# A change to a kernel

A Trainium2 kernel in raw Bass. Each change is traced through the code before it is run; then its result is given, and at the end why.

## The inputs

From the reference program:

~~~python
D_MODEL = 2048
BATCH = 1
SEQ = 256
DEPTH = 1
HEAD_DIM = 128
BRANCH_W = D_MODEL // 2
N_BRANCH = 3
NSA_HEADS = BRANCH_W // HEAD_DIM
NSA_KV_HEADS = NSA_HEADS // 4
NSA_GROUP = NSA_HEADS // NSA_KV_HEADS
CMP_BLOCK = 32
CMP_STRIDE = 16
SEL_BLOCK = 64
SEL_TOPK = 16
WINDOW = 512
Q_BLOCK = 128
SEL_QCHUNK = 16
SB_HEADS = BRANCH_W // HEAD_DIM
HG_DK = 128
HG_DV = 128
HG_HEADS = BRANCH_W // HG_DV
HG_CHUNK = 64
D_FF = 256 * ((8 * D_MODEL // 3 + 255) // 256)
CONV_W = 3
REL_BUCKETS = 32
REL_MAX_DIST = 128
EPS = 1e-6
NEG = -1e30
TINY = 1e-30
NSA_Q = NSA_HEADS * HEAD_DIM
NSA_KV = NSA_KV_HEADS * HEAD_DIM
NSA_GATE = 3 * NSA_HEADS
SB_W = SB_HEADS * HEAD_DIM
HG_KW = HG_HEADS * HG_DK
HG_VW = HG_HEADS * HG_DV
SPLIT_SIZES = (NSA_Q,) + (NSA_KV,) * 6 + (NSA_GATE,) + (SB_W,) * 3 + (HG_KW, HG_KW, HG_VW, HG_VW, N_BRANCH * D_MODEL)
IN_COLS = sum(SPLIT_SIZES)
N_HEADS = 4
BRANCH_WIDTH = N_HEADS * HEAD_DIM
N_BRANCHES = 4
DIFF_DIM = HEAD_DIM // 2
IDX_HEADS = 16
def setup_inputs(seed=0):
    out = dict(first_inputs(seed))
    for name, value in second_inputs(seed + 1).items():
        if name != "x":
            out[name + "_2"] = value
    return out
def setup_inputs(seed=0):
    import zlib
    import numpy as np
    out = dict(_drawn_inputs(seed))
    spreads = {}
    factors = {'norm_attn': 3.96,
     'nsa_q_gain': 8.0,
     'nsa_k_gain': 8.0,
     'cmp_pos': 8.0,
     'rel_bias': 7.347,
     'hg_norm_gain': 8.0,
     'norm_ffn': 4.158,
     'conv_b': 4.206,
     'diff_lq1_2': 64.0,
     'diff_lk1_2': 6.183,
     'diff_lq2_2': 42.048,
     'diff_lk2_2': 31.096,
     'diff_subln_w_2': 42.788,
     'norm_w_2': 3.713,
     'fox_b_f_2': 8.0}
    for name, (base, spread) in spreads.items():
        noise = np.random.default_rng([zlib.crc32(name.encode()), seed]).standard_normal(out[name].shape)
        drawn = base * np.exp(spread * noise) if base else spread * noise
        out[name] = jnp.asarray(drawn.astype(out[name].dtype))
    for name, factor in factors.items():
        out[name] = (out[name] * factor).astype(out[name].dtype)
    return out
~~~

## The kernel

This version passes the check below. Parts that the changes do not touch are left out, as marked.

~~~python
from contextlib import ExitStack
import math
import concourse.bass as bass
import numpy as np
from concourse import mybir
F32 = mybir.dt.float32
F32R = mybir.dt.float32r
I32 = mybir.dt.int32
ALU = mybir.AluOpType
ACT = mybir.ActivationFunctionType
AX = mybir.AxisListType.X
T = 256
P = 128
D = 2048
KT = D // P
HEADS = 8
KV = 2
# ... lines 18 to 31 left out
RING = 4
# ... lines 33 to 39 left out
BLK = BT * P
N_NSA = 21
N_SB = 24
N_SB1 = 8
N_HG = 32
N_CW = 4
WOVEN = (0, 1, 0, 0, 1, 0)
N_G = 16
N_Y = 8
N_O = 16
N_UP = 2 * FT
N_DN = FT
N_B = 57
N_Z = 16
N_Y2 = 4
# ... lines 55 to 58 left out
B_HG = B_SB2 + N_SB - N_SB1
B_G = B_HG + N_HG
B_G0 = B_G + 2 * N_G
B_Y = B_G0 + N_G
B_O = B_Y + 3 * N_Y
B_UP = B_O + N_O
B_DN = B_UP + N_UP
B_B = B_DN + N_DN
B_Z = B_B + N_B
B_G2 = B_Z + N_Z
# ... lines 69 to 76 stand in the diff
        if g <= n < g + 4:
            return g
    return None
def plain_end(n, end):
    return min([g for g in V_GROUPS if g > n] + [end])
def use(n):
    v = 2 * sum(n >= g + 4 for g in V_GROUPS)
    if n < B_WOVEN + len(WOVEN):
        return n - v - WOVEN[:max(0, n - B_WOVEN)].count(0)
    if n <= B_DN:
        return n - v - N_CW
    return n - v - N_CW - N_DN - max(0, min(n - B_Y2, 4 * N_Y2))
# ... lines 89 to 116 left out
BK = 66
def build(nc, wstream, xT_d, const_d, vec_d, tab_d, hot_d, out):
    bias_d = nc.dram_tensor("bias_scratch", (N_BROW, P, PITCH), F32, kind="Internal").ap()
# ... lines 120 to 126 stand in the diff
        o_raw = base
        o_hi = o_raw + RING * BLK * 4
        o_hh = o_hi + RING * BLK * 4
# ... lines 130 to 132 left out
        top = [o_small]
        def at(name, shape, offset, dt=F32):
            return nc.alloc_sbuf_tensor_at(name, shape, dt, offset=offset)
        def small(name, cols, dt=F32):
            t = at(name, [P, cols], top[0], dt)
            top[0] += (cols * 4 + 31) // 32 * 32
            return t
        raw = [at(f"raw{i}", [P, BLK], o_raw + i * BLK * 4) for i in range(RING)]
        whi = [at(f"whi{i}", [P, BLK], o_hi + i * BLK * 4, F32R) for i in range(RING)]
        wlo = [at(f"wlo{i}", [P, BLK], o_raw + i * BLK * 4, F32R) for i in range(RING)]
        HX = at("HX", [P, 2 * KT, T], o_hh, F32R)
        HH, HL = HX[:, 0:KT, :], HX[:, KT:2 * KT, :]
        XR = at("XR", [P, KT, T], o_hh)
        A = at("arena", [P, 92, T], o_ar)
        SCR = at("scratch", [P, KT * T], o_ar + 76 * TILE)
        XT = at("XT", [P, KT, T], o_ar + 76 * TILE)
        GL = at("GL", [P, KT * T], o_hl)
# ... lines 150 to 164 left out
        ACTX = at("ACTX", [P, 2, FT, T], o_ar, F32R)
        ACTH, ACTL = ACTX[:, 0, :, :], ACTX[:, 1, :, :]
        cbuf = at("cbuf", [P, 2, 2, T], o_ar + 88 * TILE)
        YH = at("YH", [P, 16, T], o_ar + 40 * TILE, F32R)
        YL = at("YL", [P, 16, T], o_ar + 58 * TILE, F32R)
# ... lines 170 to 177 left out
        cst = small("cst", N_CONST)
        vec = small("vec", N_VEC)
        negge = small("negge", P, F32R)
        ones_r = small("ones_r", P, F32R)
# ... lines 182 to 194 stand in the diff
        lsf = small("lsf", 5 * 8)
# ... lines 196 to 203 stand in the diff
            return cst[:, c:c + n]
        ones, ident = ones_r[:, :].bitcast(F32), C(C_ID)
        gps = [ctx.enter_context(nc.psum_tensor(f"gemm{i}", [P, 512], F32)) for i in range(2)]
        M = ctx.enter_context(nc.psum_tensor("mix", [P, 6, 512], F32))
# ... lines 208 to 211 left out
        def early_bank(r, j):
            if r == 0:
                return gps[j % 8][:, :] if j % 8 < 2 else M[:, (1, 2, 3, 4, 0, 5)[j % 8 - 2], :]
            return gps[(use((0, B_UP, B_B)[r]) + j) % 2][:, :] if j % 6 < 2 else M[:, j % 6 - 1, :]
        def y_banks(u):
# ... lines 217 to 222 stand in the diff
 sq_ready sq_sum acc_ready xg_ready xg_h xg_l f_taps hp_ready rstd_ready ss_ready ln_ready fin_out hh_ready h_ready
 fin_sq warm_zero hi_ready lo_ready hi_piece lo_piece x_high x_low gemm_done evac_done
 act_step dve_step g0_sig
 nsa_qk blk_f blk_h blk_l gelu_act gelu_dve
 cmp_ready cmp_mm v_half gexp gate_ready
 bias_in0 bias_in1
# ... lines 229 to 235 stand in the diff
 y_f y_h y_l out_done
 att_s att_logit att_max att_exp att_p att_pt att_ptc att_o att_out
 head_sq sum_hi head_ss head_rstd""".split()
# ... lines 239 to 244 stand in the diff
        raw_in = [ctx.enter_context(nc.semaphore(f"raw_in{i}")) for i in range(RING)]
        bias_in = [s["bias_in0"], s["bias_in1"]]
        class Step:
            def __init__(self, eng, sem):
                self.eng, self.sem, self.n, self.it, self.per = eng, sem, 0, 0, 0
            def mark(self, ins):
                ins.then_inc(self.sem, 1)
                self.n += 1
                return ins
            def hold(self):
                self.eng.wait_ge(self.sem, self.n + self.it * self.per)
# ... lines 256 to 258 left out
        def blocks(eng, n0, count, body, step=None, per=0):
            loops = count // RING
            if loops > 1:
                with eng.Fori(0, loops) as it:
                    if step:
                        step.it, step.per = it, per * RING
                        began = step.n
                    for j in range(RING):
                        body(it * RING + (n0 + j), (n0 + j) % RING, it + (n0 + j) // RING, it * RING + j, j)
                    if step:
                        assert step.n - began == per * RING, (step.n - began, per)
                if step:
                    step.it, step.per = 0, 0
                    step.n = began + per * RING * loops
                done = loops * RING
            else:
                done = 0
            for j in range(done, count):
                body(n0 + j, (n0 + j) % RING, (n0 + j) // RING, j, j)
# ... lines 278 to 292 left out
        def pick(view, i):
            if isinstance(i, int):
                return view[i]
            return view[bass.ds(i, 1), :, :].rearrange("o p t -> (o p) t")
# ... lines 297 to 337 left out
        MG2, tmp2 = tiles(16, 32), (tiles(32, 36), tiles(36, 40))
        block = ctx.enter_context(nc.Block())
        @block.sync
        def _(sp):
            def load(n, slot):
                g = group_of(n) if isinstance(n, int) else None
                if g is None:
                    sp.dma_start(raw[slot][:, :], pick(wstream, stream_index(n))).then_inc(raw_in[slot], 16)
                    return
                four, to = fourth(n - g), raw[slot][:, :].rearrange("p (c x) -> p c x", c=4)
                if g == B_V0:
                    sp.dma_start(to[:, 0:2, :], wstream[g - 2:g, :, four].rearrange("c p x -> p c x")).then_inc(v0_sem(slot), 16)
                    src, to = wstream[g + 2:g + 4, :, four].rearrange("c p x -> p c x"), to[:, 2:4, :]
                else:
                    src = wstream[g:g + 4, :, four].rearrange("c p x -> p c x")
                sp.dma_start(to, src).then_inc(raw_in[slot], 16)
            def reload(n, slot, turn, i, j):
                sp.wait_ge(s["gemm_done"], n + 1)
                load(n + RING, slot)
            def reloads(a, b):
                while a < b:
                    n = 4 if group_of(a + RING) else plain_end(a + RING, b + RING) - RING - a
# ... lines 360 to 371 stand in the diff
                sp.dma_start(raw[n][:, fourth(k)], wstream[n][:, fourth(k)]).then_inc(piece_sem(n, k), 16)
            load_x(0, 2, x_in[0])
            sp.dma_start(vec[:, 0:V_QG], vec_d[:, 0:V_QG]).then_inc(s["gains_in"], 16)
# ... lines 375 to 383 left out
            sp.dma_start(raw[3][:, 0:1024], wstream[3][:, 0:1024]).then_inc(half_in, 16)
            sp.dma_start(raw[3][:, 1024:2048], wstream[3][:, 1024:2048]).then_inc(raw_in[3], 16)
            blocks(sp, 0, RING, reload)
            sp.dma_start(vec[:, V_QG:], vec_d[:, V_QG:]).then_inc(s["const_in"], 16)
            sp.dma_start(cst[:, C_ID:], const_d[:, C_ID:]).then_inc(s["const_in"], 16)
            for n in range(RING, 3 * RING):
                reload(n, n % RING, n // RING, 0, 0)
            reloads(3 * RING, B_WOVEN - RING)
# ... lines 392 to 401 stand in the diff
                             ).then_inc(s["out_done"], 16)
            sp.wait_ge(s["out_done"], (len(OUT_AT) - 1) * 16)
        @block.gpsimd
        def _(pool):
# ... lines 406 to 418 left out
                pool.dma_start(btile[i % 2][:, 0:T], flat[:, 127:127 + T]).then_inc(bias_in[i % 2], 16)
                pool.dma_start(btile[i % 2][:, T:SEG], flat[:, 255:255 + P]).then_inc(bias_in[i % 2], 16)
# ... lines 421 to 428 stand in the diff
                return slice(4 * k, 4 * k + 4)
            for h in range(HEADS):
# ... lines 431 to 433 left out
            for r in range(4):
                pool.wait_ge(gate_out[r], 8 * 16)
# ... lines 436 to 438 left out
            for k in range(4):
                beside(B_Y + N_Y + k)
                if k == 0:
                    pool.wait_ge(s["evac_done"], use(B_Y + N_Y))
                gates_back(1, SCR[:, :], k)
            for k in range(4):
                beside(B_Y + 2 * N_Y + k)
                pool.dma_start(XT1[:, quarter(k), :], xT_d[:, quarter(k), :]).then_inc(s["x_back"], 16)
            for k in range(4):
                pool.wait_ge(s["evac_done"], use(B_O + 4 * k + 4))
                pool.dma_start(x1_d[:, quarter(k), :], XT1[:, quarter(k), :]).then_inc(s["x_saved"], 16)
            pool.wait_ge(s["x_saved"], 64)
            for k in range(4):
                beside(B_DN + k)
                pool.dma_start(XR[:, quarter(k), :], x1_d[:, quarter(k), :]).then_inc(s["x_back"], 16)
# ... lines 454 to 462 left out
            for k in range(3 * HEADS2):
# ... lines 464 to 466 left out
                elif k == 1:
                    pool.wait_ge(s["evac_done"], use(B_Z))
# ... lines 469 to 473 left out
            pool.wait_ge(s["y_f"], 4)
            for i in range(-7, 4 * N_Y2 - 2):
# ... lines 476 to 483 stand in the diff
                    pool.dma_start(XT2[:, quarter(k), :], x2_d[:, quarter(k), :]).then_inc(s["x2_back"], 16)
            pool.wait_ge(s["x2_back"], 64)
        @block.tensor
        def _(pe):
            def mm3(ps, w, mh, ml, slot, first, last, **kw):
                pe.matmul(ps, whi[slot][:, w], mh, start=first, stop=False, **kw)
                pe.matmul(ps, whi[slot][:, w], ml, start=False, stop=False, **kw)
                return pe.matmul(ps, wlo[slot][:, w], mh, start=False, stop=last, **kw)
            def mm2(bank, w, mh, mx, slot, first, last):
                def high():
                    return pe.matmul(bank.rearrange("p (c t) -> p c t", c=2), whi[slot][:, w], mx, start=first, stop=last)
                def low():
                    return pe.matmul(bank[:, 0:T], wlo[slot][:, w], mh, start=False, stop=False)
# ... lines 497 to 501 left out
            def cols(t):
                return slice(t * P, (t + 1) * P)
# ... lines 504 to 518 left out
            def project(n0, count, mh, ml, fresh=None):
                u0 = use(n0)
                def body(n, slot, turn, i, j):
                    pe.wait_ge(s["lo_ready"], n + 1)
                    u, bank = u0 + i, (u0 + j) % 2
                    if not (isinstance(u, int) and u < 2):
                        pe.wait_ge(s["evac_done"], u - 1)
                    for q in range(4 if fresh else 1):
                        ks = range(4 * q, 4 * q + 4) if fresh else range(KT)
                        if fresh:
                            pe.wait_ge(fresh[0], fresh[1] + q + 1)
                        ins = group(gps[bank][:, :], ks, KT, cols, mh, ml, slot)
                    ins.then_inc(s["gemm_done"], 1)
                blocks(pe, n0, count, body)
            def values(n, fresh=None):
                g, slot = group_of(n), n % RING
                b, u = n - g, use(g)
                wh = whi[slot][:, :].rearrange("p (c k f) -> p k c f", c=4, k=4)
                wl = wlo[slot][:, :].rearrange("p (c k f) -> p k c f", c=4, k=4)
# ... lines 538 to 547 stand in the diff
                        if t and B_HG < g < B_G:
                            if k == 0:
                                pe.wait_ge(s["xv"], b // 2 + 1)
                            xh, xl = XV[kk // 8][0][:, kk % 8, :], XV[kk // 8][1][:, kk % 8, :]
# ... lines 552 to 558 stand in the diff
                u0 = use(n0)
                def body(n, slot, turn, i, j):
                    pe.wait_ge(s["lo_ready"], n + 1)
                    pe.wait_ge(s["evac_done"], u0 + i - 1)
                    for c in range(2):
                        ins = group(y_banks(u0 + j)[:, c, :], range(8), 8, lambda k: cols(c * 8 + k), lambda k: x[:, k, :],
# ... lines 565 to 571 stand in the diff
                    pe.wait_ge(sem, count)
                    for b in range(2):
                        if k0 == 0:
                            pe.wait_ge(s["lo_ready"], n0 + b + 1)
                            pe.wait_ge(s["evac_done"], free or u0 + b - 1)
                        ins = group(gps[(u0 + b) % 2][:, :], range(k0, k1), KT, cols, mh, mx, (n0 + b) % RING)
                        if k1 == KT:
# ... lines 579 to 584 stand in the diff
            def xk(k):
                return HX[:, k::KT, :]
            def ux(r, k):
                return UX[r][:, k::U_STEP[r], :]
            at = [0]
            def advance(count, fresh=None):
                while count:
# ... lines 592 to 594 left out
                    else:
                        n = min(count, plain_end(at[0], N_BLOCKS) - at[0])
# ... lines 597 to 599 left out
            def norm_sums(r):
                bank = sums[r]
# ... lines 602 to 624 left out
            def turn(ps, src, n=P, p0=0):
                return pe.transpose(ps, src, ident[p0:p0 + n, p0:p0 + n])
# ... lines 627 to 820 left out
            def down(c, kk, k, slot, low, first=False, last=False):
                one = isinstance(k, int)
                if low:
                    mh = ACTH[:, k, :] if one else ACTH[:, bass.ds(k, 1), :].rearrange("p o t -> p (o t)")
                    return pe.matmul(down_bank(c)[:, 0:T], wlo[slot][:, cols(kk * 8 + c)], mh, start=False, stop=False)
                mx = ACTX[:, :, k, :] if one else ACTX[:, :, bass.ds(k, 1), :].rearrange("p a o t -> p a (o t)")
# ... lines 827 to 836 left out
            for half in range(2):
                n0 = B_DN + half * (N_DN // 2)
# ... lines 839 to 915 left out
            def scores(i):
                kind, h = i // HEADS2, i % HEADS2
# ... lines 918 to 926 left out
            for i in range(4 * HEADS2):
                kind, h = i // HEADS2, i % HEADS2
# ... lines 929 to 934 left out
                turn(M[:, 2, T:SEG], e[:, P:T]).then_inc(s["att_pt"], 1)
# ... lines 936 to 947 left out
                pt = SCR[:, 3072:3072 + SEG]
                v = A[:, b0 + 8 + h, :]
# ... lines 950 to 955 stand in the diff
                    pe.wait_ge(s["y_l"], 4 if i else 1)
# ... lines 957 to 969 stand in the diff
            n = N_BLOCKS - 1
            pe.wait_ge(s["lo_ready"], n + 1)
            for k in range(KT):
                ins = mm3(M[:, 0, 0:T], cols(k), HH[:, k, :], HL[:, k, :], n % RING, k == 0, k == KT - 1)
            ins.then_inc(s["gemm_done"], 1)
# ... lines 975 to 981 left out
        def _(act):
            me = Step(act, s["act_step"])
            f = act.activation
            def split(n, slot, turn):
                if isinstance(n, int) and group_of(n) == B_V0:
                    act.wait_ge(v0_sem(slot), 32)
                act.wait_ge(raw_in[slot], (turn + 1) * 16)
                f(whi[slot][:, :], raw[slot][:, :], ACT.Copy).then_inc(s["hi_ready"], 1)
# ... lines 990 to 994 left out
            def plain(n0, count, take=None):
                def body(n, slot, turn, i, j):
                    ahead(n, slot, turn)
                    if take:
                        take(n, (use(n0) + j) % 2, i, j, turn - (n0 + j) // RING)
                blocks(act, n0, count if n0 + count < N_BLOCKS else count - AHEAD, body)
                if n0 + count >= N_BLOCKS:
                    for j in range(count - AHEAD, count):
                        body(n0 + j, (n0 + j) % RING, (n0 + j) // RING, j, j)
            def to_scratch(began):
                def take(n, bank, i, j, it):
                    c = i + began
                    act.wait_ge(s["evac_done"], c + (use(B_G0) + 1))
                    d = SCR[:, c * T:(c + 1) * T] if isinstance(i, int) else SCR[:, bass.ds(c * T, T)]
                    f(d, d, ACT.Sigmoid).then_inc(s["g0_sig"], 1)
# ... lines 1010 to 1012 left out
            def advance(count):
                while count:
                    first, end, take = [x for x in stages if x[0] <= at[0] < x[1]][0]
# ... lines 1016 to 1210 left out
            f(tiles(36, 44), tiles(36, 44), ACT.Exp, scale=-0.5).then_inc(s["head_rstd"], 1)
            def operand(n):
                if n == 1:
                    act.wait_ge(s["o_l"], 1)
                if n == 2:
                    act.wait_ge(s["gemm_done"], B_Y + N_Y)
                o = (0, 20, 44)[n]
                f(OH[n % 2][:, :, :], A[:, o:o + 8, :], ACT.Copy).then_inc(s["o_h"], 1)
            def gate(n, g, chunks):
                for k in chunks:
                    act.wait_ge(gate_in[n % 3], 64 * (n // 3) + 16 * (k + 1))
                    f(g[:, k * 1024:(k + 1) * 1024], g[:, k * 1024:(k + 1) * 1024], ACT.Sigmoid).then_inc(s["g_sig"], 1)
# ... lines 1223 to 1228 stand in the diff
            advance(1)
            operand(1)
            advance(B_Y - at[0])
            def second(m):
                if 2 <= m < N_Y + 2:
                    act.wait_ge(s["evac_done"], use(B_Y) + m - 1)
                elif m >= N_Y + 2:
                    act.wait_ge(s["y_done"], m - N_Y - 1)
                u = use(B_Y + m)
                act.wait_ge(s["gemm_done"], B_Y + m + 1)
                f(tiles(68 + 2 * (u % 2), 70 + 2 * (u % 2)).rearrange("p (c t) -> p c t", c=2), y_banks(u)[:, :, T:2 * T], ACT.Copy
                  ).then_inc(s["y_second"], 1)
# ... lines 1241 to 1265 left out
            def conv(n, bank, i, j):
# ... lines 1267 to 1274 left out
                if j % 2:
                    pair = half(i, j)
# ... lines 1277 to 1280 left out
            def hi(pair, b):
                act.wait_ge(s["f_act"], pair + 1)
                dst = ACTH[:, pair, :] if isinstance(pair, int) else ACTH[:, bass.ds(pair, 1), :].rearrange("p o t -> p (o t)")
# ... lines 1284 to 1352 left out
            for i in range(4 * HEADS2):
# ... lines 1354 to 1372 left out
                if i == 3 * HEADS2:
                    y_high(3)
                    act.wait_ge(s["head_ss"], 4)
                    f(SCR[:, 0:1024], M[:, 4:6, :].rearrange("p a b -> p (a b)"), ACT.Sqrt,
                      bias=cst[:, C_EPS:C_EPS + 1], scale=1.0 / P).then_inc(s["head_rstd"], 1)
# ... lines 1378 to 1380 left out
            advance(B_Y2 - 2 - at[0])
            gate(2, SCR, (0, 1))
            advance(1)
            gate(2, SCR, (2, 3))
            advance(1)
            plain(B_Y2, N_Y2)
            for i in range(N_Y2, 4 * N_Y2):
                n, k = i // N_Y2, i % N_Y2
# ... lines 1389 to 1399 stand in the diff
                f(rstd[:, token_half(h)], M[:, 4 + h, 0:P], ACT.Sqrt, bias=cst[:, C_EPS:C_EPS + 1], scale=1.0 / D
                  ).then_inc(s["ln_ready"], 1)
        @block.vector
        def _(dve):
            me = Step(dve, s["dve_step"])
            tt, ts, stt = dve.tensor_tensor, dve.tensor_scalar, dve.scalar_tensor_tensor
            def split(n, slot, turn):
                dve.wait_ge(s["hi_ready"], n + 1)
                if isinstance(n, int) and n == N_NSA - 1:
                    w = whi[slot][:, :].rearrange("p (k c) -> p k c", c=P)
                    r = raw[slot][:, :].rearrange("p (k c) -> p k c", c=P)
                    tt(w[:, :, 32:56], r[:, :, 0:24], w[:, :, 0:24].bitcast(F32), ALU.subtract).then_inc(s["lo_ready"], 1)
                    return
                tt(wlo[slot][:, :], raw[slot][:, :], whi[slot][:, :].bitcast(F32), ALU.subtract).then_inc(s["lo_ready"], 1)
# ... lines 1414 to 1419 left out
            def plain(n0, count, u0=0, take=None, per=0):
                def body(n, slot, turn, i, j):
                    if take:
                        loop[0] = turn - (n0 + j) // RING
                        take(n, u0, i, j)
                    ahead(n, slot, turn)
                blocks(dve, n0, count if n0 + count < N_BLOCKS else count - AHEAD, body, me, per)
                if n0 + count >= N_BLOCKS:
                    for j in range(count - AHEAD, count):
                        body(n0 + j, (n0 + j) % RING, (n0 + j) // RING, j, j)
            at = [0]
            def join(dst, bank):
                return dve.tensor_reduce(dst, halves(bank), AX, ALU.add)
            def to_arena(dst0):
                def take(n, u0, i, j):
                    dve.wait_ge(s["gemm_done"], n + 1)
                    join(tile(i + dst0), gps[(u0 + j) % 2][:, :]).then_inc(s["evac_done"], 1)
                return take
            def woven(n, u0, i, j):
                k = n - B_WOVEN
                if WOVEN[k]:
                    dve.wait_ge(s["gemm_done"], n + 1)
                    join(tile(20 + N_SB1 - 1 + sum(WOVEN[:k])), gps[use(n) % 2][:, :]).then_inc(s["evac_done"], 1)
            def values(group, began):
                def take(n, u0, i, j):
                    if i + began < 3:
                        return
                    u, v = use(V_GROUPS[group]), V_ARENA[group]
                    for t in range(2):
                        if t == 0:
                            dve.wait_ge(s["v_half"], group + 1)
                        else:
                            dve.wait_ge(s["gemm_done"], n + 1)
                        bank, w = gps[(u + t) % 2], slice(t * P, t * P + P)
                        if group == 0:
                            d = A[:, v:v + 8, w].rearrange("p (a b) t -> p a b t", b=4)[:, :, 0:2, :]
                            src = bank[:, :].rearrange("p (a b t) -> p a b t", a=2, b=2)
                        else:
                            d, src = A[:, v:v + 4, w], bank[:, :].rearrange("p (b t) -> p b t", b=4)
                        dve.tensor_copy(d, src).then_inc(s["evac_done"], 1)
                return take
# ... lines 1461 to 1476 stand in the diff
                    dve.wait_ge(s["gemm_done"], n + 1)
                    c = i + began
                    if isinstance(i, int) and c >= 12:
                        dve.wait_ge(gate_out[c % 4], 2 * N_G // 4 * 16)
                    d = SCR[:, c * T:(c + 1) * T] if isinstance(i, int) else SCR[:, bass.ds(c * T, T)]
                    join(d, gps[(u0 + j) % 2][:, :]).then_inc(s["evac_done"], 1)
                return take
            def value_stage(group):
                return (V_GROUPS[group], V_GROUPS[group] + 4, lambda i: values(group, i))
            stages = (value_stage(0), (N_NSA - 1, B_SB, lambda i: to_gates),
# ... lines 1487 to 1498 stand in the diff
                    n = min(count, end - at[0])
                    plain(at[0], n, use(at[0]), take(at[0] - first))
# ... lines 1501 to 1510 left out
            def normed(r, k, sem):
                c = slice(4 * k, 4 * k + 4)
                if r == 0:
                    for i in range(4 * k, 4 * k + 4):
                        ins = stt(NM[0][:, i, :], XT[:, i, :], gain(0, i), rstd[:, :], ALU.mult, ALU.mult)
                    ins.then_inc(sem, 1)
                    return
                tt(NM[r][:, c, :], XG[r][:, c, :], rstd[:, :].unsqueeze(1).to_broadcast([P, 4, T]), ALU.mult).then_inc(sem, 1)
# ... lines 1519 to 1562 left out
            def no_squares():
                dve.memset(sqt[:, :], 0.0)
                me.mark(dve.memset(sqsum[:, :], 0.0))
# ... lines 1566 to 1630 left out
            for j in range(2):
                src = tiles(8 + 2 * j, 10 + 2 * j).rearrange("p (g t) -> p g t", g=KV)
                dst = blkF[:, j, :, 0:30].rearrange("p l (g n) -> p l g n", g=KV)
# ... lines 1634 to 1679 left out
            pair = [x.rearrange("p (g n) -> p g n", g=KV) for x in (kc[:, 0:30], gl[:, 64:94])]
# ... lines 1681 to 1801 left out
            def branch(first, mg, tmp, gate, began=0, sigs=0):
                def take(n, u0, i, j):
                    dve.wait_ge(s["y_second"], n + (1 - B_Y))
                    banks, y = y_banks(u0 + j), tmp[(u0 + j) % 2]
                    g, d = lookup(gate, (i + began) * 2, 512), lookup(mg, (i + began) * 2, 512)
                    y2 = y.rearrange("p (c t) -> p c t", c=2)
                    both = tt(y2, y2, banks[:, :, 0:T], ALU.add)
                    if first:
                        me.link(both)
                        tt(d, y, g, ALU.mult).then_inc(s["evac_done"], 1)
                    else:
                        both.then_inc(s["evac_done"], 1)
                        dve.wait_ge(s["evac_done"], u0 + i + 1)
                        dve.wait_ge(s["g_sig"], sigs + (began + i) // 2 + 1)
                        me.link(tt(y, y, g, ALU.mult))
                        tt(d, d, y, ALU.add).then_inc(s["y_done"], 1)
                return take
            def merged_low(done, mg, i, w):
                dve.wait_ge(s["mg_h"], done)
                tt(HL[:, w * i:w * i + w, :], A[:, mg + w * i:mg + w * i + w, :],
                   HH[:, w * i:w * i + w, :].bitcast(F32), ALU.subtract).then_inc(s["mg_l"], 1)
            def residual(r, x):
                def take(n, u0, i, j):
                    if r == 3 and isinstance(i, int) and i == KT - 1:
                        return
                    dve.wait_ge(s["gemm_done"], n + 1)
                    d = x[:, i, :] if isinstance(i, int) else x[:, bass.ds(i, 1), :].rearrange("p o t -> p (o t)")
                    bank = gps[(u0 + j) % 2]
                    me.link(tt(d, d, bank[:, T:2 * T], ALU.add))
                    tt(d, d, bank[:, 0:T], ALU.add).then_inc(s["evac_done"], 1)
                    dve.wait_ge(s["evac_done"], u0 + i + 1)
                    square_up(r, d, i)
# ... lines 1834 to 1860 left out
            take = residual(1, XT1)
# ... lines 1862 to 1895 left out
            u0 = u = use(B_UP)
            early(1, B_UP, lambda i: taps(u + i, i, i % 4, i // 2))
            began = me.n
# ... lines 1899 to 1902 left out
                    join(btile[j % 2][:, 0:T], gps[(u0 + j) % 2][:, :]).then_inc(s["evac_done"], 1)
# ... lines 1904 to 1909 left out
            def down_tile(half, c):
# ... lines 1911 to 1914 left out
                d, bank = XR[:, 8 * half + c, :], down_bank(c)
# ... lines 1916 to 2007 left out
            def stretch(i):
                kind = i // HEADS2
                n = 2 if kind == 2 else 1
                return kind, n, SCR[:, 2048:2048 + n * SEG]
            def logits(i):
                kind, n, E = stretch(i)
# ... lines 2014 to 2043 left out
            for i in range(4 * HEADS2):
                kind, n, E = stretch(i)
# ... lines 2046 to 2073 left out
                if i in (3 * HEADS2 + 1, 3 * HEADS2 + 2):
                    b = i - 3 * HEADS2 - 1
                    dve.wait_ge(s["head_rstd"], 4)
# ... lines 2077 to 2086 left out
            advance(B_Y2 - at[0])
            def gated(i):
                n, c = i // N_Y2, slice((i % N_Y2) * 1024, (i % N_Y2 + 1) * 1024)
                dve.wait_ge(s["g_sig"], 8 + i + 1)
                dve.wait_ge(s["gemm_done"], B_Y2 + i + 1)
                gate = (SCR, tiles(0, 16), GL, SCR)[n]
                y = M[:, 2 * (i % 2):2 * (i % 2) + 2, :].rearrange("p a b -> p (a b)")
                tt(tmp2[i % 2] if n else MG2[:, c], y, gate[:, c], ALU.mult).then_inc(s["y2_out"], 1)
                if n:
                    dve.wait_ge(s["y2_out"], i + 1)
                    tt(MG2[:, c], MG2[:, c], tmp2[i % 2], ALU.add).then_inc(s["y2_sum"], 1)
# ... lines 2098 to 2110 stand in the diff
            dve.wait_ge(s["gemm_done"], N_BLOCKS)
            dve.wait_ge(s["acc_ready"], 3)
            for h in range(2):
# ... lines 2114 to 2161 left out
def kernel(**inputs):
# ... lines 2163 to 2200 left out
    def cols(at, v):
        v = v.reshape(-1, P).T
        vec[:, at:at + v.shape[1]] = v
# ... lines 2204 to 2224 left out
    ins = {"wstream": stream, "xT": np.ascontiguousarray(a["x"][0].reshape(T, KT, P).transpose(2, 1, 0)),
           "consts": const, "vecs": vec, "tables": tab, "onehot": hot}
# ... lines 2227 to 2232 left out
~~~

## The check

Each version is built for the chip and then run in the instruction-level simulator with its race detector on. The run must end, and the outputs must be finite and agree with the reference within bounds. A version can fail by a data race, a semaphore race, a deadlock, NaN or inf, wrong values, a read of memory that it has not written, or a refusal by the build. The simulator fills memory that was never written with NaN and refuses most reads of bytes that still belong to an earlier tile. The race detector takes semaphore waits and drains, with what follows from them, as order. Queue order serves between TensorE's matmuls and transposes, except in the row-tile case below; on another engine it does not order a compute instruction's write after an earlier compute instruction's read, whatever the distance. It also counts as data races, when nothing orders them, two engines on one PSUM bank and 32-partition quadrant, reads included; two matmuls from different row tiles of one tiling mode into one bank and quadrant; and two Pool instructions in which different Q7 cores both read or both write the same 16 partitions, the cores being counted from each operand's start partition. A wait on an engine's compute instruction covers its earlier compute instructions. Most reads of SBUF or PSUM bytes last written under another tensor's name are refused, padding included.

## Change 1, to the kernel above

~~~diff
--- before.py
+++ after.py
@@ -69,8 +69,11 @@
 B_Y2 = B_G2 + 4 * N_G
 B_O2 = B_Y2 + 4 * N_Y2
 N_BLOCKS = B_O2 + N_O
+B_SUMS2 = B_G2 + 44
 B_V0 = 16
 V_GROUPS = (B_V0, B_HG - 8, B_HG - 4, B_HG + 16, B_HG + 20) + tuple(B_B + 8 + 12 * i for i in range(HEADS2))
+N_VALUES = len(V_GROUPS)
+V_GROUPS += tuple(range(B_G2, B_Y2, 4))
 V_ARENA = (14, 36, 40, 60, 64, 8, 20, 32, 44)
 def group_of(n):
     for g in V_GROUPS:
@@ -120,7 +123,8 @@
     row_d = nc.dram_tensor("row_scratch", (N_BROW, SEG), F32, kind="Internal").ap()
     x1_d = nc.dram_tensor("x1_scratch", (P, KT, T), F32, kind="Internal").ap()
     x2_d = nc.dram_tensor("x2_scratch", (P, KT, T), F32, kind="Internal").ap()
-    gate_d = nc.dram_tensor("gate_scratch", (6 * N_G, P, T), F32, kind="Internal").ap()
+    gate_d = nc.dram_tensor("gate_scratch", (2 * N_G, P, T), F32, kind="Internal").ap()
+    gate2_d = nc.dram_tensor("gate2_scratch", (4, 4, 2, P, 512), F32, kind="Internal").ap()
     with ExitStack() as ctx:
         base = (nc.sbuf_base + 63) // 64 * 64
         TILE = T * 4
@@ -182,13 +186,14 @@
         tab = small("tab", N_BROW)
         btile = [small(f"btile{i}", SEG) for i in range(2)]
         rstd = small("rstd", T)
+        o_gates = top[0]
         gates = small("gates", T)
+        vc = small("vc", T)
         gate6 = small("gate6", HEADS * 6)
         gtmp = small("gtmp", 64)
         sc = small("sc", 32)
         st = small("st", 32)
         kc = small("kc", 32)
-        vc = small("vc", T)
         gl = small("gl", 64 * 5)
         fsig = [gates, vc]
         tm = small("tm", 2 * 32)
@@ -196,8 +201,8 @@
         sel = small("sel", 24)
         top8 = small("top8", 16)
         lam = small("lam", 16)
-        gring = [[SCR[:, 3072 + i * T:3072 + (i + 1) * T] for i in range(4)],
-                 [A[:, 56, :], A[:, 57, :], gates[:, :], vc[:, :]]]
+        gring = [SCR[:, 3072 + i * T:3072 + (i + 1) * T] for i in range(4)]
+        gring2 = [A[:, 56:58, :].rearrange("p a t -> p (a t)"), at("gates_vc", [P, 2 * T], o_gates)[:, :]]
         assert top[0] <= nc.sbuf_usable_end, (top[0], nc.sbuf_usable_end)
         sqsum, sqt = gates, vc
         def C(c, n=P):
@@ -217,6 +222,9 @@
             return M[:, 2 * (u % 2):2 * (u % 2) + 2, :]
         def down_bank(c):
             return gps[c][:, :] if c < 2 else M[:, c - 2, :]
+        def gate_bank(g, t):
+            k = (g - B_G2) // 4
+            return M[:, 4 + t, :] if k % 2 else gps[(use(g) + t) % 2][:, :]
         def halves(bank):
             return bank.rearrange("p (c t) -> p t c", c=2)
         names = """gains_in ones_in const_in tab_in bias_rows bias_evac row_out bias_out
@@ -229,7 +237,7 @@
  sb_q sb_z sb_lg sb_lm sb_r sb_a sb_am sb_o sb_out
  hg_ln hg_k hg_kq hg_kl hg_d xv hg_x0 hg_x1 hg_x2 hg_s hg_a hg_c hg_cc
  hg_o hg_ge hg_out
- o_h o_l y_second g_sig y_done y2_out y2_sum mg_h mg_l x_back x_saved
+ o_h o_l y_second g_sig y_done y2_out y2_sum mg_t mg_h mg_l x_back x_saved
  c_id f_exp f_act f_hi f_lo dn_tile xd_done x2_saved x2_back
  z_sig fox_mm tm_c fs_ln fs_ls fs_lb fs_bias
  ik_copied ix_s ix_r ix_acc lam_p lam_e
@@ -239,6 +247,7 @@
         s = {n: ctx.enter_context(nc.semaphore(n)) for n in names}
         x_in = [ctx.enter_context(nc.semaphore(f"x_in{i}")) for i in range(5)]
         gate_out = [ctx.enter_context(nc.semaphore(f"gate_out{i}")) for i in range(4)]
+        gate2_out = [ctx.enter_context(nc.semaphore(f"gate2_out{i}")) for i in range(2)]
         gate_in = [ctx.enter_context(nc.semaphore(f"gate_in{i}")) for i in range(3)]
         piece_in = [[ctx.enter_context(nc.semaphore(f"piece_in{n}{q}")) for q in range(3)] for n in range(3)]
         half_in = ctx.enter_context(nc.semaphore("half_in"))
@@ -360,12 +369,14 @@
                     n = min(n, b - a)
                     blocks(sp, a, n, reload)
                     a += n
-            def spill(layer, first, u0):
-                def body(n, slot, turn, i, j):
-                    reload(n, slot, turn, i, j)
-                    sp.wait_ge(s["evac_done"], i + (u0 + 1))
-                    sp.dma_start(pick(gate_d, i + first), gring[layer][j % 4]).then_inc(gate_out[j % 4], 16)
-                return body
+            def spill(n, slot, turn, i, j):
+                reload(n, slot, turn, i, j)
+                sp.wait_ge(s["evac_done"], i + (use(B_G) + 1))
+                sp.dma_start(pick(gate_d, i), gring[j % 4]).then_inc(gate_out[j % 4], 16)
+            def spill2(k):
+                for t in range(2):
+                    sp.wait_ge(s["evac_done"], use(B_G2 + 4 * k) + t + 1)
+                    sp.dma_start(gate2_d[k // 4, k % 4, t], gring2[t]).then_inc(gate2_out[t], 16)
             def load_x(a, b, sem):
                 sp.dma_start(XT[:, a:b, :], xT_d[:, a:b, :]).then_inc(sem, 16)
             def load_piece(n, k):
@@ -392,10 +403,13 @@
             for n in range(B_WOVEN - RING, B_WOVEN + len(WOVEN) + 1):
                 reload(n, n % RING, n // RING, 0, 0)
             reloads(B_WOVEN + len(WOVEN) + 1, B_G)
-            blocks(sp, B_G, 2 * N_G, spill(0, 0, use(B_G)))
+            blocks(sp, B_G, 2 * N_G, spill)
             reloads(B_G0, B_G2)
-            blocks(sp, B_G2, 4 * N_G, spill(1, 2 * N_G, use(B_G2)))
-            blocks(sp, B_Y2, N_BLOCKS - RING - B_Y2, reload)
+            for n in range(B_G2, B_Y2 + 1):
+                reload(n, n % RING, n // RING, 0, 0)
+                if n > B_G2 and (n - B_G2) % 4 == 0:
+                    spill2((n - B_G2) // 4 - 1)
+            blocks(sp, B_Y2 + 1, N_BLOCKS - RING - B_Y2 - 1, reload)
             for k, (a, b) in enumerate(zip(OUT_AT, OUT_AT[1:])):
                 sp.wait_ge(s["fin_out"], k + 1)
                 sp.dma_start(out[P * a:P * b, :].rearrange("(k p) t -> p k t", p=P), NM[3][:, a:b, :]
@@ -421,8 +435,12 @@
             def gates_back(n, dst, k):
                 if n >= 3 or k:
                     pool.wait_ge(gate_in[n % 3], 64 * (n // 3) + 16 * k)
-                pool.dma_start(dst[:, k * 1024:(k + 1) * 1024].rearrange("p (k t) -> p k t", t=T),
-                               gate_d[n * N_G + 4 * k:n * N_G + 4 * k + 4].rearrange("k p t -> p k t")).then_inc(gate_in[n % 3], 16)
+                to = dst[:, k * 1024:(k + 1) * 1024]
+                if n < 2:
+                    to, src = to.rearrange("p (k t) -> p k t", t=T), gate_d[n * N_G + 4 * k:n * N_G + 4 * k + 4].rearrange("k p t -> p k t")
+                else:
+                    to, src = to.rearrange("p (t x) -> p t x", t=2), gate2_d[n - 2, k].rearrange("t p x -> p t x")
+                pool.dma_start(to, src).then_inc(gate_in[n % 3], 16)
             def beside(n):
                 pool.wait_ge(s["gemm_done"], n)
             def quarter(k):
@@ -476,8 +494,8 @@
                 beside(B_Y2 + i)
                 n, k = (i + 7) // 4, (i + 7) % 4
                 if k == 0 and n < 4:
-                    for r in range(4):
-                        pool.wait_ge(gate_out[r], (8 + 4 * n + 4) * 16)
+                    for t in range(2):
+                        pool.wait_ge(gate2_out[t], (4 * n + 4) * 16)
                 if n < 4:
                     gates_back(2 + n, (SCR, tiles(0, 16), GL, SCR)[n], k)
                 elif n == 4:
@@ -538,10 +556,13 @@
                 pe.wait_ge(s["lo_ready"], n + 1)
                 if fresh:
                     pe.wait_ge(fresh[0], fresh[1] + b + 1)
+                gate = (g - B_G2) // 4
                 for t in range(2):
-                    if b == 0:
-                        pe.wait_ge(s["evac_done"], u + t - 1)
-                    bank = gps[(u + t) % 2][:, :].rearrange("p (c f) -> p c f", c=4)
+                    if b == 0 and gate != 1:
+                        pe.wait_ge(s["evac_done"], u + t - (1 if gate < 1 else 3))
+                    if b == 0 and g == B_SUMS2:
+                        pe.wait_ge(s["head_rstd"], 4)
+                    bank = (gps[(u + t) % 2][:, :] if gate < 0 else gate_bank(g, t)).rearrange("p (c f) -> p c f", c=4)
                     for k in range(4):
                         kk = 4 * b + k
                         xh, xl = HH[:, kk, cols(t)], HL[:, kk, cols(t)]
@@ -552,7 +573,7 @@
                         pe.matmul(bank, xh, wh[:, k], start=kk == 0, stop=False)
                         pe.matmul(bank, xl, wh[:, k], start=False, stop=False)
                         ins = pe.matmul(bank, xh, wl[:, k], start=False, stop=kk == KT - 1)
-                    if b == 3 and t == 0:
+                    if b == 3 and t == 0 and gate < 0:
                         ins.then_inc(s["v_half"], 1)
                 ins.then_inc(s["gemm_done"], 1)
             def branch(n0, x):
@@ -565,7 +586,7 @@
                                     lambda k: x[:, k::8, :], slot)
                     ins.then_inc(s["gemm_done"], 1)
                 blocks(pe, n0, N_Y, body)
-            def pair(n0, sem, marks, mh, mx, between=None, free=None):
+            def pair(n0, sem, marks, mh, mx, between=None, free=None, after={}):
                 u0, k0 = use(n0), 0
                 pe.wait_ge(s["evac_done"], free or u0 - 1)
                 for count, k1 in marks:
@@ -579,6 +600,8 @@
                             ins.then_inc(s["gemm_done"], 1)
                         if between and between[1] == k1 and b == 0:
                             norm_sums(between[0])
+                    if k1 in after:
+                        merged_turn(after[k1])
                     k0 = k1
             def hk(k):
                 return HH[:, k, :]
@@ -950,6 +973,15 @@
                 pe.matmul(M[:, 3, 0:T], v[:, 0:P], pt[:, 0:T], start=True, stop=False)
                 pe.matmul(M[:, 3, P:T], v[:, P:T], pt[:, T:SEG], start=False, stop=True).then_inc(s["att_o"], 1)
             advance(B_Y2 - at[0])
+            def merged_turn(q):
+                pe.wait_ge(s["y2_sum"], 2 * N_Y2 + q + 1)
+                if q:
+                    pe.wait_ge(s["mg_l"], N_Y + q)
+                for t in range(2):
+                    for c in range(4):
+                        o = q * 1024 + t * 512 + c * P
+                        ins = turn(M[:, 4 + c // 2, (c % 2) * T + t * P:(c % 2) * T + t * P + P], MG2[:, o:o + P])
+                ins.then_inc(s["mg_t"], 1)
             for i in range(4 * N_Y2):
                 n = B_Y2 + i
                 if i in (0, N_Y2):
@@ -957,13 +989,20 @@
                 pe.wait_ge(s["lo_ready"], n + 1)
                 if i >= 2:
                     pe.wait_ge(s["y2_out"], i - 1)
-                for c in range(4):
+                wh = whi[n % RING][:, :].rearrange("p (c k f) -> p k c f", c=4, k=4)
+                wl = wlo[n % RING][:, :].rearrange("p (c k f) -> p k c f", c=4, k=4)
+                for t in range(2):
+                    bank = M[:, 2 * (i % 2) + t, :].rearrange("p (c f) -> p c f", c=4)
                     for k in range(4):
                         kk = 4 * (i // N_Y2) + k
-                        ins = mm3(M[:, 2 * (i % 2) + c // 2, (c % 2) * T:(c % 2 + 1) * T], cols(c * 4 + k),
-                                  YH[:, kk, :], YL[:, kk, :], n % RING, k == 0, k == 3)
+                        yh, yl = YH[:, kk, cols(t)], YL[:, kk, cols(t)]
+                        pe.matmul(bank, yh, wh[:, k], start=k == 0, stop=False)
+                        pe.matmul(bank, yl, wh[:, k], start=False, stop=False)
+                        ins = pe.matmul(bank, yh, wl[:, k], start=False, stop=k == 3)
                 ins.then_inc(s["gemm_done"], 1)
-            pair(B_O2, s["mg_l"], [(N_Y + i + 1, 4 * i + 4) for i in range(N_Y2)], hk, xk)
+                if i > 3 * N_Y2:
+                    merged_turn(i - 3 * N_Y2 - 1)
+            pair(B_O2, s["mg_l"], [(N_Y + i + 1, 4 * i + 4) for i in range(N_Y2)], hk, xk, after={8: 3})
             project(B_O2 + 2, N_O - 3, hk, xk)
             def sum_half(h, squares, first):
                 return pe.matmul(M[:, 4 + h, 0:P], ones, squares[:, token_half(h)], start=first, stop=not first)
@@ -1223,6 +1262,10 @@
             def merged_high(sem, done, mg, i, w):
                 act.wait_ge(sem, done)
                 f(HH[:, w * i:w * i + w, :], A[:, mg + w * i:mg + w * i + w, :], ACT.Copy).then_inc(s["mg_h"], 1)
+            def turned_high(q):
+                act.wait_ge(s["mg_t"], q + 1)
+                f(HH[:, 4 * q:4 * q + 4, :].rearrange("p a t -> p (a t)"), M[:, 4:6, :].rearrange("p a b -> p (a b)"), ACT.Copy
+                  ).then_inc(s["mg_h"], 1)
             advance(1)
             act.wait_ge(s["hg_out"], 1)
             operand(0)
@@ -1389,11 +1432,13 @@
                 gate(2 + n, (tiles(0, 16), GL, SCR)[n - 1], (k,))
                 if i < 4 * N_Y2 - 1:
                     plain(B_Y2 + i, 1)
-                if n == 3 and k:
-                    merged_high(s["y2_sum"], 2 * N_Y2 + k, 16, k - 1, 4)
-            merged_high(s["y2_sum"], 3 * N_Y2, 16, N_Y2 - 1, 4)
+                if n == 3 and k > 1:
+                    turned_high(k - 2)
             plain(B_O2 - 1, 1)
-            plain(B_O2, N_O)
+            turned_high(2)
+            plain(B_O2, 1)
+            turned_high(3)
+            plain(B_O2 + 1, N_O - 1)
             act.preload_act_table_set("sqrt_and_others")
             for h in range(2):
                 act.wait_ge(s["ss_ready"], 4 + h)
@@ -1461,16 +1506,26 @@
             def to_gates(n, u0, i, j):
                 dve.wait_ge(s["gemm_done"], n + 1)
                 join(gates[0:56, :], gps[(u0 + j) % 2][0:56, :]).then_inc(s["evac_done"], 1)
-            def to_ring(layer, began):
+            def gate_values(k):
+                def take(n, u0, i, j):
+                    if n % 4 != (B_G2 + 3) % 4:
+                        return
+                    dve.wait_ge(s["gemm_done"], n + 1)
+                    for t in range(2):
+                        if k:
+                            dve.wait_ge(gate2_out[t], 16 * k)
+                        dve.tensor_copy(gring2[t], gate_bank(B_G2 + 4 * k, t)).then_inc(s["evac_done"], 1)
+                return take
+            def to_ring(began):
                 def take(n, u0, i, j):
                     dve.wait_ge(s["gemm_done"], n + 1)
                     r = (j + began) % 4
-                    turns = (j + began) // 4 + layer * 2 * N_G // 4
+                    turns = (j + began) // 4
                     if not isinstance(i, int):
                         dve.wait_ge(gate_out[r], (loop[0] + turns) * 16)
                     elif turns:
                         dve.wait_ge(gate_out[r], turns * 16)
-                    join(gring[layer][r], gps[(u0 + j) % 2][:, :]).then_inc(s["evac_done"], 1)
+                    join(gring[r], gps[(u0 + j) % 2][:, :]).then_inc(s["evac_done"], 1)
                 return take
             def to_scratch(began):
                 def take(n, u0, i, j):
@@ -1487,12 +1542,13 @@
                       (B_SB, B_WOVEN, lambda i: to_arena(20 + i)), (B_WOVEN, B_WOVEN + len(WOVEN), lambda i: woven),
                       (B_WOVEN + len(WOVEN), B_HG - 8, lambda i: to_arena(20 + N_SB1 - 1 + sum(WOVEN) + i)),
                       value_stage(1), value_stage(2), (B_HG, B_HG + 16, lambda i: to_arena(44 + i)),
-                      value_stage(3), value_stage(4), (B_HG + 24, B_G, lambda i: to_arena(68 + i)), (B_G, B_G0, lambda i: to_ring(0, i)),
+                      value_stage(3), value_stage(4), (B_HG + 24, B_G, lambda i: to_arena(68 + i)), (B_G, B_G0, to_ring),
                       (B_G0, B_Y, to_scratch),
                       value_stage(5), (B_B + 12, B_B + 20, lambda i: to_arena(12 + i)),
                       value_stage(6), (B_B + 24, B_B + 32, lambda i: to_arena(24 + i)),
                       value_stage(7), (B_B + 36, B_B + 44, lambda i: to_arena(36 + i)),
-                      value_stage(8), (B_B + 48, B_Z, lambda i: to_arena(48 + i)), (B_Z, B_G2, lambda i: to_arena(58 + i)), (B_G2, B_Y2, lambda i: to_ring(1, i)))
+                      value_stage(8), (B_B + 48, B_Z, lambda i: to_arena(48 + i)), (B_Z, B_G2, lambda i: to_arena(58 + i))) + tuple(
+                          (B_G2 + 4 * k, B_G2 + 4 * k + 4, lambda i, k=k: gate_values(k)) for k in range(4 * N_Y2))
             def advance(count):
                 while count:
                     first, end, take = [x for x in stages if x[0] <= at[0] < x[1]][0]
@@ -2098,13 +2154,17 @@
             for i in range(3 * N_Y2):
                 gated(i)
                 plain(B_Y2 + i, 1)
+            def turned_low(q):
+                dve.wait_ge(s["mg_h"], N_Y + q + 1)
+                tt(HL[:, 4 * q:4 * q + 4, :].rearrange("p a t -> p (a t)"), M[:, 4:6, :].rearrange("p a b -> p (a b)"),
+                   HH[:, 4 * q:4 * q + 4, :].rearrange("p a t -> p (a t)").bitcast(F32), ALU.subtract).then_inc(s["mg_l"], 1)
             for i in range(3 * N_Y2, 4 * N_Y2):
                 gated(i)
-                if i > 3 * N_Y2:
-                    merged_low(N_Y + i - 3 * N_Y2, 16, i - 3 * N_Y2 - 1, 4)
-                if i == 4 * N_Y2 - 1:
-                    merged_low(N_Y + N_Y2, 16, N_Y2 - 1, 4)
+                if i > 3 * N_Y2 + 1:
+                    turned_low(i - 3 * N_Y2 - 2)
                 plain(B_Y2 + i, 1)
+            turned_low(2)
+            turned_low(3)
             dve.wait_ge(s["x2_back"], 64)
             plain(B_O2, N_O, use(B_O2), residual(3, XT2), 3)
             d = XT2[:, KT - 1, :]
~~~

### Trace

1. Hunks in order.
 - Constants: `B_SUMS2`, `N_VALUES`; 16 groups of 4 blocks from B_G2 to B_Y2 appended to `V_GROUPS`.
 - DRAM: `gate_d` shrinks to 2*N_G; new `gate2_d` (4,4,2,P,512).
 - SBUF: `vc` moved beside `gates`; `gring2` = A tiles 56..57 and a new name `gates_vc` over gates+vc.
 - `gate_bank`: gps for even groups, M banks 4,5 for odd ones. Semaphores `mg_t`, `gate2_out[2]`.
 - SP: `spill` for layer one, `spill2` per group. Pool: `gates_back` from `gate2_d`.
 - PE: `values` handles gates; `pair` gains `after`; `merged_turn`; Y2 swaps its operands.
 - ACT: `turned_high`. DVE: `gate_values`, `turned_low`, `to_ring` without layer.

2. Do the counts agree? `use` subtracts 2 for each finished group, so a four-block group counts as 2 evacuations. `gate_values` increments `evac_done` twice, at the fourth block only (`n % 4 != (B_G2 + 3) % 4`). With U = use(B_G2), group k gives U+2k+1 and U+2k+2. `spill2(k)` waits use(B_G2+4k)+t+1, the same numbers. From B_Y2 on all 25 groups are subtracted, and the Y2 blocks are removed by the `min(n - B_Y2, ...)` term, so B_O2 starts at U+32. Consistent.

3. Loads. `reloads(B_G0, B_G2)` reaches a = B_G2-4, where `group_of(a + RING)` is a group, and takes 4 integer blocks. The new loop loads B_G2+4 to B_Y2+4 with integers. `blocks(sp, B_Y2 + 1, ...)` then covers 27 blocks and loads B_Y2+5 to B_O2+15. Each load still adds 16 to `raw_in[slot]`, so ACT's turn counts hold. Block b of a group carries four column tiles times k = 4b..4b+3, and `kk = 4 * b + k` matches.

4. PE banks for gate groups. Group 0 uses gps and waits u+t-1, the previous holder of that bank. Group 2 has u = U+4 and waits U+1+t, group 0's copy of the same bank. Group 3 waits u+t-3, group 1's copy. The last, group 15, waits for group 13. Each bank is started at kk=0 once over all 512 columns, so no second start clears a partial sum. DVE reads group k while PE writes the other pair, so gate traffic alone has no collision.

5. Group 1 has no wait for M banks 4,5, and groups 9 and 11 straddle the head sums in those banks. Can a head-sum reader or writer meet them? Group 11 waits `head_rstd` 4 before its first matmul, and ACT raises that with the instruction reading M[:, 4:6]. That closes the later side. On the earlier side, the PE head-sum lines, the `scores` banks and the advance counts are left out. Whether group 9's DVE copy precedes the sums depends on where `head_sq`/`sum_hi` come in DVE order. Whether the sums precede block B_G2+44 in PE order depends on the same lines. No printed line contradicts either; this stays the residual risk.

6. Ring buffers. `gates` has 1024 bytes, a multiple of 32, so vc follows directly and `gates_vc` covers exactly both. DVE writes `gring2[1]` and SP reads it under the one name. The old ring first wrote A56, A57, gates and vc at blocks 0..3; the new one writes them at block 3, so no earlier user is met sooner. Does any later read under `gates` or `vc` find foreign bytes? The old spill overwrote the same bytes until B_Y2, so old values could not have survived it either; `square_up` is left out, and nothing printed reads them unwritten.

7. Spill protocol. DVE group k waits `gate2_out[t]` 16k, so one DMA per semaphore is in flight, which meets the Trainium skill's warning (DMA: Bandwidth & Descriptors) that two in-flight DMAs sharing a semaphore can fill one another's count. `spill2(k-1)` follows `reload(B_G2+4k)`, needing block 4k's matmul, which of the gate copies needs at most group k-2's. DVE group k runs after block 4k+3, already loaded or loaded without it. No cycle. Pool waits (4n+4)*16, spills 0..4n+3. For n=3 at i=5, spill 15 follows block B_Y2's matmul and needs nothing later. DRAM reads are ordered.

8. Layouts. Stationary x tokens, moving weights, output [token, 4*128]. `gate2_d[k // 4, k % 4, t]` returns as (t x), 1024 columns. Y2 bank 2*(i%2)+t is also [token, 512], and flattening gives (t x). The product matches. `wh` is "(c k f)", equal to the old `cols(c * 4 + k)`. `merged_turn` takes q*1024+t*512+c*P and puts it at c*T+t*P in banks 4,5; flattened, that is HH[4q+c, t*P..]. Correct.

9. Operands. The Y2 matmul has 128 stationary columns and 512 moving, one fp32 bank. `turned_low` has one PSUM and one SBUF input; the Trainium skill (PSUM) allows VectorE at most one tensor input from PSUM. ACT reads fp32 PSUM into HH. MG2 and the identity are fp32. All legal.

10. Tail schedule on banks 4,5. Turn 0 follows i=13, waits y2_sum 9 (gated(12)); DVE had copied group 15 earlier, so the banks are free. ACT at i=14 does `turned_high(0)` on mg_t 1. DVE at i=14 does gated(14), whose gemm is raised before turn 1, then `turned_low(0)` on mg_h N_Y+1. PE turn 1 waits mg_l N_Y+1, so no writer meets ACT's or DVE's reads, and DVE reads only after ACT. Then i=15: gated(15), `turned_low(1)`; turn 2 waits y2_sum 11 and mg_l N_Y+2. All satisfiable.

11. Does the pair deadlock? It needs lo_ready B_O2+2 before any gemm_done of B_O2. DVE's `plain(B_Y2 + 15)` precedes `turned_low(2)`; the old pair needed the same split before residual's first gemm wait, so AHEAD is at least 2 and block B_O2+1 is ready there. ACT's `plain(B_O2 - 1, 1)` precedes `turned_high(2)`. After k1=8, turn 3 waits y2_sum 12 and mg_l N_Y+3, from `turned_low(2)`. ACT's `plain(B_O2, 1)` splits at most B_O2+3, whose slot was freed by B_O2-1. Then high(3), low(3), mark N_Y+4. No cycle.

12. HH and HL overwrites. `turned_high` waits mg_t, a PE instruction after all gate matmuls, so HH's readers are done. If GL shares HL's bytes (`o_hl` is left out), gated(8..11) read GL, and DVE's own wait on y2_out closes each before `turned_low(0)`. The later norm `sum_half` in bank 4+h waits in left-out lines, on squares naturally made after `turned_low(3)`.

13. Weighing. Counts, layouts, the spill ring and the turn chain all close. The riskiest new access is the odd gate groups in M banks 4,5; the gate-to-gate part is closed by `u + t - (1 if gate < 1 else 3)` and the later side of the head sums by `pe.wait_ge(s["head_rstd"], 4)`. The side before the sums is not printed; were it wrong, a PSUM data race would come first. The forecast is a pass.

Verdict before the run: it passes the check (chance of passing: 69 in 100).

### Result

The version read memory that it had not written, or went out of bounds.

~~~text
RuntimeError: Attempt to read data for sbuf tensor gates_96 (id: 53) accessed memory that's potentially conflicting with
  - gates_vc_109 (line 139, 
~~~

## Why change 1 failed

Another version passed the same check. Against the failing version:

~~~diff
--- before.py
+++ after.py
@@ -2166,6 +2166,7 @@
             turned_low(2)
             turned_low(3)
             dve.wait_ge(s["x2_back"], 64)
+            no_squares()
             plain(B_O2, N_O, use(B_O2), residual(3, XT2), 3)
             d = XT2[:, KT - 1, :]
             dve.wait_ge(s["gemm_done"], N_BLOCKS)
~~~

The rule is the check's own: most reads of bytes last written under another tensor's name are refused. The message names the pair `gates` and `gates_vc`.

The change adds `at("gates_vc", [P, 2 * T], o_gates)` over `gates` and `vc`. `gate_values` fills it with `dve.tensor_copy(gring2[t], ...)`, last for group 15. The same storage serves the norm: `sqsum, sqt = gates, vc`. After the gates, `residual(3, XT2)` calls `square_up`, whose body is left out. The refused read is likely its accumulation into `sqsum`: `no_squares` zeroes both buffers, and nothing printed rewrites them under their own names between group 15 and `residual(3, XT2)`.

The passing kernel reached that point with stale gate values too, but `to_ring` had written them as `gates[:, :]` and `vc[:, :]`, so the name rule was met. Why the values stayed within bounds is not printed.

The added `no_squares()` writes both buffers under their own names after the last spill has been read back. If `square_up` accumulates from the first block, this also removes foreign terms from the sum, so it is a cure; otherwise it satisfies only the check. A chip knows no tensor names; whether stale bytes would harm its result is unclear (not run).

The trace in hindsight. Step 6 went wrong. It noted that `gates_vc` covers exactly `gates` and `vc`, then closed with "nothing printed reads them unwritten" and the argument that old values could not have survived the old spill either. That tests whether the values were wanted, not under which name the bytes were last written. The old spill satisfied the name rule by writing `gates[:, :]` and `vc[:, :]`; the new one does not.

Three printed places pointed at the read: `sqsum, sqt = gates, vc`, the two memsets in `no_squares`, which a buffer needs only if it is read before it is overwritten, and `square_up(r, d, i)` in the last residual, with no `no_squares()` before `plain(B_O2, N_O, use(B_O2), residual(3, XT2), 3)`. Step 13 then ranked the PSUM banks as the riskiest access and dropped this alias. The recounted semaphore numbers in steps 2, 3, 7 and 10 hold.

To carry over. When a change lays a new tensor name over existing buffers, follow each old name and alias to its next use after a write under the new name, and check that the bytes it reads were written again under the old name first, accumulations included; most reads without that are refused.
